# A change to a kernel

A Trainium2 kernel in raw Bass. Each change is traced through the code before it is run; then its result is given, and at the end why.

## The inputs

From the reference program:

~~~python
D_MODEL = 1024
BATCH = 1
SEQ = 1024
DEPTH = 2
DEC_BATCH = 8
DEC_SEQ = 8
PAST_LEN = 2048
PAGE_SIZE = 128
N_A = DEPTH // 2
N_B = DEPTH - N_A
D_RNN = D_MODEL
N_LRU_BLOCKS = 4
LRU_BW = D_RNN // N_LRU_BLOCKS
CONV_W = 4
C_GATE = 8.0
N_HEADS = 16
N_KV_HEADS = 4
HEAD_DIM = 64
GROUP = N_HEADS // N_KV_HEADS
WINDOW = 128
ATTN_BLOCK = WINDOW
N_BUCKETS = 32
MAX_DISTANCE = 128
D_FF = 3 * D_MODEL
FFN_CONV_W = 3
EPS = 1e-6
NEG_INF = -1e30
kernel_name = "yoco_rglru_swa_sink_convffn_step"
~~~

The reference program's inputs, by name, type and shape:

~~~text
x_prompt: float32 [1, 1024, 1024]
x_sample: float32 [8, 8, 1024]
state_lru_h: float32 [1, 8, 1024]
state_lru_conv: float32 [1, 8, 3, 1024]
state_ffn_conv: float32 [2, 8, 2, 3072]
cache_k_win: float32 [8, 128, 4, 64]
cache_v_win: float32 [8, 128, 4, 64]
a_norm: float32 [1, 1024]
a_w_in: float32 [1, 1024, 2048]
a_conv_w: float32 [1, 4, 1024]
a_conv_b: float32 [1, 1024]
a_gate_r_w: float32 [1, 4, 256, 256]
a_gate_r_b: float32 [1, 1024]
a_gate_i_w: float32 [1, 4, 256, 256]
a_gate_i_b: float32 [1, 1024]
a_lambda: float32 [1, 1024]
a_w_out: float32 [1, 1024, 1024]
kv_norm: float32 [1024]
w_kv: float32 [1024, 512]
b_kv: float32 [512]
k_norm: float32 [64]
b_norm: float32 [1, 1024]
w_q: float32 [1, 1024, 1024]
b_q: float32 [1, 1024]
q_norm: float32 [1, 64]
sinks: float32 [1, 16]
w_o: float32 [1, 1024, 1024]
b_o: float32 [1, 1024]
rel_bias: float32 [32, 16]
f_norm: float32 [2, 1024]
f_w_up: float32 [2, 1024, 6144]
f_conv_w: float32 [2, 3, 3072]
f_conv_b: float32 [2, 3072]
f_w_down: float32 [2, 3072, 1024]
~~~

## The kernel

This version passes the check below. Parts that the changes do not touch are left out, as marked.

~~~python
from contextlib import ExitStack
import numpy as np
import concourse.bass as bass
from concourse import mybir
P = 128
F32 = mybir.dt.float32
F32R = mybir.dt.float32r
ACT = mybir.ActivationFunctionType
ALU = mybir.AluOpType
AX_X = mybir.AxisListType.X
ds = bass.ds
D = 1024
# ... lines 13 to 16 left out
T = SEQ + NS
KD = D // P
LRU_BLOCKS = 4
CONV_W = 4
D_FF = 3 * D
FT = D_FF // P
FFN_W = 3
HEADS = 16
# ... lines 25 to 29 left out
BUCKETS = 32
# ... lines 31 to 34 left out
CHUNKS = [(0, 384), (384, 384), (768, 320)]
FB = 6
NFB = FT // FB
FV = 384
# ... lines 39 to 48 left out
NPROW = 48
# ... lines 50 to 56 left out
        self.eng, self.sem, self.at = eng, sem, 0
# ... lines 58 to 65 left out
def build(nc, A):
    with ExitStack() as ctx:
        def sem(name):
            return ctx.enter_context(nc.semaphore(name))
# ... lines 70 to 79 left out
        nhi = take("nhi", [P, KD, T], F32R)
        nlo = take("nlo", [P, KD, T], F32R)
# ... lines 82 to 87 left out
        convin = take("convin", [P, 1120], F32)
        y = take("y", [P, T], F32)
        rstd = take("rstd", [P, T], F32)
        t1 = take("t1", [P, T], F32)
        t2 = take("t2", [P, T], F32)
        pcol = take("pcol", [P, KD, NPROW + 4], F32)
# ... lines 94 to 119 left out
        bias = take("bias", [P, HEADS, 2 * WIN], F32)
# ... lines 121 to 148 left out
        pool_seq = sem("pool_seq")
        sq_done = sem("sq_done")
        sq_added = sem("sq_added")
        stat_ready = sem("stat_ready")
        stat_sqrt = sem("stat_sqrt")
# ... lines 154 to 159 stand in the diff
        conv_done = sem("conv_done")
        stash_done = sem("stash_done")
        gelu_done = sem("gelu_done")
        hhi_done = sem("hhi_done")
        hlo_done = sem("hlo_done")
# ... lines 165 to 181 left out
        strip_in = sem("strip_in")
# ... lines 183 to 196 left out
        hnorm = sem("hnorm")
# ... lines 198 to 211 left out
        strip_dram = nc.dram_tensor("strip", [HEADS * P * FV], F32, kind="Internal").ap()
        strip_in_sb = at("strip_in_sb", [BUCKETS + 1, FV + HEADS], F32, reg_h + (KD + 2) * T * 4)
        ksq = at("ksq", [P, T], F32, reg_h + (KD + 2) * T * 4 + 4 * 960)
        strip_sb2 = at("strip_sb2", [HEADS, FV], F32, reg_h + (KD + 2) * T * 4 + 4 * (FV + HEADS))
        def chunk(c):
            return ds(CHUNKS[c][0], CHUNKS[c][1])
        def bank(b, c):
            return ps[:, b, 0:CHUNKS[c][1]]
# ... lines 220 to 222 left out
        def gate_tiles(c, m):
            if m == 0:
                return t1[:, :], t2[:, :]
            if isinstance(c, int) and c == LRU_BLOCKS - 1:
                return tlast[:, 0, :], tlast[:, 1, :]
            return tuple(z[:, ds(2 * c + 2 + i, 1), :].rearrange("p o t -> p (o t)") for i in range(2))
        def requests(ap):
            return ap.rearrange("p (b t) -> p b t", b=DEC_B)
        def w_cols(w, col):
            return w.rearrange("(k p) n -> p k n", p=P)[:, :, ds(col, P)]
# ... lines 233 to 235 left out
        setup += [("x", tt, half) for tt in range(6, 9) for half in range(2)]
        setup += [("f", half) for half in range(2)]
        SET_BANK = [0, 1, 2, 3, 4, 5] + [0, 1, 2, 3, 4, 5] + [0, 1] + [2, 1, 4, 5, 2, 1] + [6, 7]
        SET_END = [6, 14, 20]
        SQ_ACT = [4, 6, 6]
# ... lines 241 to 246 stand in the diff
                return (ps[:, bank_no, 0:4 * NPROW].rearrange("p (k c) -> p k c", k=4), pcol[:, 4 * h:4 * h + 4, 0:NPROW])
            if job[0] == "f":
                h = job[1]
                return (ps[:, bank_no, 0:12 * NFROW].rearrange("p (k c) -> p k c", k=12),
                        fcol[:, 12 * h:12 * h + 12, :])
# ... lines 252 to 267 left out
        NSTEP = len(steps)
        STATE0 = [0, 8, 14]
        def state_jobs(layer):
# ... lines 271 to 276 left out
            for m in range(FT // 4):
# ... lines 278 to 281 left out
        def prep_jobs():
            jobs = []
            for m in range(4):
                outs = []
                for q in range(4):
                    blk, a = 2 * m + q // 2, q % 2
                    src = (t1, t2)[a]
# ... lines 289 to 304 left out
        def _(eng):
# ... lines 306 to 373 left out
            with nc.allow_non_contiguous_dma(reason="a few single elements"):
                eng.dma_start(sinkb[:, :], bass.AP(A["sinks"].tensor, 0, [[0, P], [1, HEADS]])).then_inc(sink_in, 16)
# ... lines 376 to 407 left out
            def attention_data():
# ... lines 409 to 434 left out
                eng.dma_start(A["k_win_p"][0].rearrange("w h d -> w (h d)"), kvrow[:, 0, :]).then_inc(win_out, 16)
                eng.dma_start(A["v_win_p"][0].rearrange("w h d -> w (h d)"), vt[:, NB - 1, :]).then_inc(win_out, 16)
# ... lines 437 to 469 left out
        def _(pe):
# ... lines 471 to 509 left out
            def unit(n, s, nk, mhi, mlo, before=None, stats_of=None):
# ... lines 511 to 515 left out
                for c in range(3):
                    piece(n, s, c, nk, mhi, mlo, before if stats_of is None else stats_between)
            def stats(v, c):
                if v == 0:
                    pe.wait_ge(sq_added, sum(SQ_ACT[:c + 1]))
                    pe.wait_ge(sq_dve, c + 1)
                else:
                    pe.wait_ge(sq_added, sq_base(v) + 22 + c)
# ... lines 524 to 526 left out
                last = pe.matmul(out, ones[:, :], t2[:, chunk(c)], start=True, stop=(v > 0))
                if v == 0:
                    last = pe.matmul(out, ones[:, :], convin[:, ds(384, CHUNKS[c][1])], start=False, stop=True)
                last.then_inc(stat_ready, 1)
            def first_pair(n, u, v, slots=None):
# ... lines 532 to 539 left out
                for c in range(3):
                    for s in range(2):
# ... lines 542 to 544 left out
                        piece(n, s, c, KD, nhi, nlo,
# ... lines 546 to 552 left out
                        elif (v, c, s) == (0, 0, 1):
                            pe.wait_ge(tr_act, SET_END[2] // 2)
                            pe.wait_ge(tr_dve, SET_END[2] // 2)
                        elif (v, c, s) == (0, 1, 1):
                            pe.wait_ge(stat_sqrt, 3)
# ... lines 558 to 565 stand in the diff
            set_up(SET_END[1] - 2, SET_END[1])
            pe.wait_ge(tr_act, SET_END[1] // 2)
            pe.wait_ge(tr_dve, SET_END[1] // 2)
            def lru_block(c, first=False):
                if first:
                    first_pair(0, 0, 0)
                else:
                    for s in range(2):
                        unit(4 * c, s, KD, nhi, nlo)
                for s in range(2):
                    unit(4 * c + 1, s, KD, nhi, nlo)
# ... lines 577 to 581 left out
            with pe.Fori(1, LRU_BLOCKS) as c:
# ... lines 583 to 587 left out
            for ks in (range(KD - 2), range(KD - 2, KD)):
                for s in range(2):
# ... lines 590 to 592 left out
                    for c in range(3):
                        if ks[0] == 0:
                            pe.wait_ge(bank_free[3 * s + c], N_OUT)
                        for k in ks:
# ... lines 597 to 600 left out
                            w, out = ds(k * P, P), bank(3 * s + c, c)
                            pe.matmul(out, whi[s][:, w], nhi[:, k, chunk(c)], start=(k == 0), stop=False)
                            pe.matmul(out, whi[s][:, w], nlo[:, k, chunk(c)], start=False, stop=False)
                            last = pe.matmul(out, wlo[s][:, w], nhi[:, k, chunk(c)], start=False, stop=(k == KD - 1))
                        if ks[0] > 0:
                            last.then_inc(bank_ready[3 * s + c], 1)
            with pe.Fori(1, KD // 2 - 1) as i:
                for s in range(2):
                    unit(N_OUT + i, s, KD, nhi, nlo)
# ... lines 610 to 635 left out
            def state_job(layer, m):
                if m == 0:
                    pe.wait_ge(stash_done, KD + (layer + 1) * FT)
# ... lines 639 to 656 left out
            def kv_slots(q):
                if q == 3:
                    pe.wait_ge(strip_in, 32)
# ... lines 660 to 707 left out
            for m in range(3, 6):
                pe.wait_ge(bank_free[m], N_O)
                if m == 4:
                    pe.wait_ge(hnorm, 2)
# ... lines 712 to 721 left out
            pe.wait_ge(hnorm, 2 + KD // 2)
            def scores(i):
                a, e, b = steps[i]
                h0 = HD * e
                if i == NSTEP // 2:
                    pe.wait_ge(hnorm, 2 + KD)
# ... lines 728 to 796 left out
            pe.wait_ge(sc_read, NSTEP)
            pe.wait_ge(pt_copied, NSTEP)
            pe.wait_ge(o_copied, NSTEP)
            unit(N_O, 0, KD, nhi, nlo, z_split(2))
            unit(N_O, 1, KD, nhi, nlo)
            with pe.Fori(1, KD // 2 - 1) as i:
                for s in range(2):
                    unit(N_O + i, s, KD, nhi, nlo)
            for s in range(2):
                unit(N_F1 - 1, s, KD, nhi, nlo, stats_of=3 if s == 1 else None)
# ... lines 807 to 822 left out
        def _(act):
            def set_up(first, end):
                for m in range(first, end, 2):
                    act.wait_ge(tr_ready, m + 1)
                    view, dst = job_out(setup[m], SET_BANK[m])
                    act.activation(dst, view, ACT.Copy).then_inc(tr_act, 1)
            def prep(n, s, cols, phase=""):
                act.wait_ge(raw_ready[s], raw_count_at(n, phase))
                wait(act, bank_ready[3 * s + 2], n)
                act.activation(whi[s][:, 0:cols], raw[s][:, 0:cols], ACT.Copy).then_inc(hi_ready[s], 1)
# ... lines 833 to 835 left out
            def square(v, k, c):
                act.wait_ge(sq_added, sq_base(v) + 3 * k + c - 2)
                act.activation(t1[:, chunk(c)], x[:, k, chunk(c)], ACT.Square).then_inc(sq_done, 1)
            def root(v, c):
                act.wait_ge(stat_ready, 3 * v + c + 1)
                act.activation(rstd[:, chunk(c)], bank(6 + c % 2, c), ACT.Sqrt, bias=epst[:, 0:1])\
# ... lines 842 to 851 stand in the diff
                            root(v, c + 1)
            def squares_in(c, ks):
                act.wait_ge(tr_act, SET_END[c] // 2)
                act.wait_ge(tr_dve, SET_END[c] // 2)
                for k in ks:
                    i = sum(SQ_ACT[:c]) + k
                    wait(act, sq_added, i - 1 if i >= 2 else 0)
                    act.activation(t1[:, ds((i % 2) * 384, CHUNKS[c][1])], x[:, k, chunk(c)], ACT.Square)\
                       .then_inc(sq_done, 1)
# ... lines 861 to 880 left out
            def evac_conv(s, n, hist, convs, stashes):
                gp, gs = sp_view(convin, hist)
                wait(act, conv_done, convs)
                wait(act, stash_done, stashes)
                for c in range(3):
                    act.wait_ge(bank_ready[3 * s + c], n + 1)
                    lo, w = CHUNKS[c]
                    b = 3 * s + c
                    if c == 2:
                        act.activation(gs[:, :, hist:], requests(ps[:, b, SEQ - lo:w]), ACT.Copy)
                        w = SEQ - lo
                    act.activation(gp[:, hist + lo:hist + lo + w], ps[:, b, 0:w], ACT.Copy).then_inc(bank_free[b], 1)
            def lru_block(c, last):
                for s in range(2):
# ... lines 895 to 897 left out
                    act.wait_ge(conv_done, 2 * kt + 2)
                    act.activation(xchi[:, s, :], y[:, :], ACT.Copy).then_inc(xc_hi, 1)
# ... lines 900 to 911 left out
                if last:
                    act.wait_ge(bank_ready[5], 4 * c + 2)
                    for k in range(KD - 2):
                        act.wait_ge(z_ready, k + 1)
                        act.activation(nhi[:, k, :], z[:, k, :], ACT.Copy).then_inc(z_hi, 1)
                for m in range(2):
                    n, kt = 4 * c + 2 + m, 2 * c + m
                    for s, t, col in zip(range(2), gate_tiles(c, m), (C_RB, C_IB)):
                        for ch in range(3):
# ... lines 921 to 923 left out
                            act.activation(t[:, chunk(ch)], bank(b, ch), ACT.Sigmoid,
                                           bias=pcol[:, ds(kt, 1), col]).then_inc(bank_free[b], 1)
                            if ch == 1:
                                prep(n + 1, s, 2 * P if m == 0 else KD * P)
                for m in range(2):
# ... lines 929 to 932 left out
                    act.activation(rstd[:, :], t, ACT.Tanh, scale=sp[:, 0, ds(kt, 1)]).then_inc(tanh_done, 1)
                    apart()
                    act.wait_ge(tanh_done, kt + 1)
                    act.activation(t, t, ACT.Exp, scale=sp[:, 1, ds(kt, 1)]).then_inc(a_ready, 1)
# ... lines 937 to 942 left out
            for k in range(KD - 2, KD):
                act.wait_ge(z_ready, k + 1)
                act.activation(nhi[:, k, :], z[:, k, :], ACT.Copy).then_inc(z_hi, 1)
            def residual(n, i, v, last_cols, phase, last=False, u=None):
                for s in range(2):
                    for c in range(3):
# ... lines 949 to 953 left out
                        act.wait_ge(sq_added, sq_base(v) + 6 * i + 3 * s + c - 2)
                        apart()
                        act.activation(t1[:, chunk(c)].rearrange("p (o t) -> p o t", o=1),
                                       x[:, ds(2 * i + s, 1), chunk(c)], ACT.Square).then_inc(sq_done, 1)
# ... lines 958 to 963 left out
            def ffn(layer, n0, v, phase):
                def block_(b, last):
                    nb = n0 + b * (FB + KD // 2)
                    def tile(j, next_cols):
# ... lines 968 to 971 left out
                        act.wait_ge(conv_done, 2 * (KD + f) + 2)
                        act.activation(y[:, :], y[:, :], ACT.Gelu_apprx_tanh).then_inc(gelu_done, 1)
                        for c in range(3):
                            act.wait_ge(bank_free[3 + c], n + 1)
                            apart()
                            act.activation(hhi[:, ds(j, 1), chunk(c)], y[:, chunk(c)].rearrange("p (o t) -> p o t", o=1),
                                           ACT.Copy).then_inc(hhi_done, 1)
# ... lines 979 to 987 left out
                    else:
                        with act.Fori(0, KD // 2 - 1) as i:
# ... lines 990 to 994 left out
                with act.Fori(0, NFB - 1) as b:
                    block_(b, False)
                block_(NFB - 1, True)
            def state_copy(layer, m):
                _, view, dst = state_jobs(layer)[m]
                act.wait_ge(fst_tr, STATE0[layer] + m + 1)
                act.activation(dst, view, ACT.Copy).then_inc(fst_cp, 1)
            def states_to_dram(layer):
                act.wait_ge(fst_cp, STATE0[layer + 1])
                act.dma_start(A["ffn_conv_p"][layer, 0], fout[0:2, :]).then_inc(states_out, 16)
                act.dma_start(A["ffn_conv_s"][layer].rearrange("b w d -> (b w) d"), fout[2:18, :])\
                   .then_inc(states_out, 16)
                if layer == 0:
                    for dst, lo, hi in ((A["lru_conv_p"][0, 0], 32, 35),
                                        (A["lru_conv_s"][0].rearrange("b w d -> (b w) d"), 0, 24),
                                        (A["lru_h_p"][0], 35, 36), (A["lru_h_s"][0], 24, 32)):
# ... lines 1011 to 1013 left out
            def head_roots(i):
                for c in range(3):
                    act.wait_ge(hmean, 3 * i + c + 1)
                    if c == 0:
                        act.wait_ge(hnorm, i)
                    act.activation(convin[:, chunk(c)], bank(6 + (3 * i + c) % 2, c), ACT.Sqrt, bias=epst[:, 0:1])\
                       .then_inc(hroot, 1)
            def kv_out(m, s, c):
                b = 3 * s + c
                dst = kf[:, s, chunk(c)] if m == 0 else (t1, t2)[s][:, chunk(c)]
                act.wait_ge(bank_ready[b], N_KV + m + 1)
                act.activation(dst, bank(b, c), ACT.Identity, bias=pcol[:, 2 * m + s, C_BKV:C_BKV + 1])\
                   .then_inc(bank_free[b], 1)
            act.wait_ge(strip_mm, 1)
            act.activation(strip_sb2[:, :], ps[0:HEADS, 7, 0:FV], ACT.Copy).then_inc(strip_cp, 1)
            for s in range(2):
                for c in range(3):
                    kv_out(0, s, c)
# ... lines 1032 to 1038 stand in the diff
            act.dma_start(strip_dram.rearrange("(h r v) -> h r v", h=HEADS, r=P), src).then_inc(strip_out, 16)
            head_roots(0)
            head_roots(1)
            def first_chunk(k):
                if k == 1:
                    for s in range(2):
                        kv_out(1, s, 1)
                elif k == 3:
                    state_copy(0, 0)
                    state_copy(0, 1)
                elif k == 5:
                    kv_out(1, 0, 2)
                    prep(N_Q, 0, KD * P, "q")
                elif k == 7:
# ... lines 1053 to 1070 left out
            def prep_out(ms):
                for m in ms:
                    if m % 2 == 0:
                        _, view, dst = jobs[m]
                        act.wait_ge(prep_tr, m + 1)
                        act.activation(dst, view, ACT.Copy).then_inc(prep_cp, 1)
# ... lines 1077 to 1111 left out
            for i in range(NSTEP):
# ... lines 1113 to 1118 left out
                if b < NB:
                    if b > 0:
                        act.activation(pt[:, 0, :], ps[:, 4, :], ACT.Copy)
                    act.activation(pt[:, 1, :], ps[:, 5, :], ACT.Copy).then_inc(pt_copied, 1)
                else:
                    act.activation(pt[:, 0, 0:256], ps[:, 4, 0:256], ACT.Copy)
                    act.activation(pt[0:DEC_T, 1, 0:256], ps[0:DEC_T, 5, 0:256], ACT.Copy).then_inc(pt_copied, 1)
            act.wait_ge(win_out, 16 * (4 + 2 * DEC_B))
            for k in range(KD):
                act.wait_ge(o_copied, NSTEP)
                act.activation(nhi[:, k, :], qz[:, k, :], ACT.Copy).then_inc(z_hi, 1)
            with act.Fori(0, KD // 2 - 1) as i:
# ... lines 1131 to 1137 left out
            for m in range(len(ends)):
                if m % 2 == 0:
                    act.wait_ge(tr_ready, NSET + m + 1)
                    view, dst = end_out(m)
                    act.activation(dst, view, ACT.Copy).then_inc(tr_act, 1)
            act.wait_ge(states_out, 16 * 8)
        @block.vector
        def _(dve):
# ... lines 1146 to 1157 left out
            def prep(n, s, cols):
                dve.wait_ge(hi_ready[s], n + 1)
                dve.tensor_tensor(wlo[s][:, 0:cols], raw[s][:, 0:cols], whi[s][:, 0:cols].bitcast(F32), ALU.subtract)\
                   .then_inc(lo_ready[s], 1)
            def recip(v, c):
                dve.wait_ge(stat_sqrt, 3 * v + c + 1)
                seq.mark(dve.reciprocal(rstd[:, chunk(c)], rstd[:, chunk(c)]))
            def norm(u, gain, v, chunks, between=None):
                if len(chunks) > 1:
                    for c in chunks:
                        norm(u, gain, v, [c], between)
# ... lines 1169 to 1192 stand in the diff
                dve.wait_ge(tr_act, SET_END[c] // 2)
                dve.wait_ge(tr_dve, SET_END[c] // 2)
                wait(dve, stat_ready, c)
                w = CHUNKS[c][1]
                part, total = convin[:, 0:w], convin[:, 384:384 + w]
                for k in range(SQ_ACT[c], KD):
                    seq.mark(dve.tensor_tensor(part if k > SQ_ACT[c] else total, x[:, k, chunk(c)], x[:, k, chunk(c)], ALU.mult))
                    seq.settle()
                    if k > SQ_ACT[c]:
                        ins = dve.tensor_tensor(total, total, part, ALU.add)
# ... lines 1203 to 1211 left out
            def first_chunk_in(k):
                if k == 0:
                    prep(0, 0, KD * P)
                elif k == 2:
                    squares_in(1)
                elif k == KD - 1:
# ... lines 1218 to 1228 left out
            seq.mark(dve.memset(convin[:, 0:CONV_W - 1], 0.0))
            lam = pcol[:, :, C_LAM]
            seq.mark(dve.tensor_scalar(spt[:, 2, :], lam, -1.0, 0.0, ALU.mult, ALU.max))
            seq.mark(dve.tensor_scalar(spt[:, 3, :], lam, 0.0, None, ALU.max))
            seq.settle()
            dve.tensor_tensor(spt[:, 0, :], spt[:, 2, :], spt[:, 3, :], ALU.add).then_inc(sp_ready, 1)
# ... lines 1235 to 1259 left out
            def conv(taps, hist, w, b, hists, free_banks, n, before):
# ... lines 1261 to 1266 left out
                for i in range(taps):
                    t = taps - 1 - i
                    for o, g, m in ((yp, gp[:, t:t + SEQ], "p"), (ys, gs[:, :, t:t + DEC_T], "s")):
# ... lines 1270 to 1275 left out
                        else:
                            ins.then_inc(conv_done, 1)
                    if i < taps - 1:
                        seq.settle()
            def lru_block(c, last, start):
# ... lines 1281 to 1294 left out
                for m in range(2):
# ... lines 1296 to 1298 left out
                    seq.mark(dve.tensor_tensor(y[:, :], xchi[:, m, :].bitcast(F32), xclo[:, m, :].bitcast(F32), ALU.add))
                    seq.settle()
                    dve.wait_ge(bank_free[5], n + 1)
                    seq.mark(dve.tensor_tensor(tb, tb, y[:, :], ALU.mult))
                    seq.settle()
                    dve.wait_ge(a_ready, kt + 1)
                    seq.mark(dve.tensor_tensor(y[:, :], ta, ta, ALU.mult))
                    seq.settle()
                    dve.scalar_tensor_tensor(y[:, :], y[:, :], 1.0, rstd[:, :], ALU.add, ALU.mult).then_inc(one_a2, 1)
                    first1, first2 = (requests(t[:, SEQ:T])[:, :, 0] for t in (ta, tb))
                    h0 = pcol[:, ds(kt, 1), C_SH:C_SH + DEC_B].rearrange("p o b -> p (o b)")
                    seq.mark(dve.tensor_tensor(h0a[:, :], first1, h0, ALU.mult))
                    seq.settle()
                    seq.mark(dve.tensor_scalar(first1, first1, 0.0, None, ALU.mult))
                    dve.wait_ge(root_ready, kt + 1)
                    seq.mark(dve.tensor_tensor(tb, tb, y[:, :], ALU.mult))
                    seq.settle()
                    seq.mark(dve.tensor_tensor(first2, first2, h0a[:, :], ALU.add))
                    seq.settle()
                    dve.tensor_tensor_scan(tb, ta, tb, 0.0, ALU.mult, ALU.add).then_inc(scan_done, 1)
                    if last:
                        dve.wait_ge(scan_done, kt + 1)
                        dve.wait_ge(z_ready, kt)
                        zt = z[:, ds(kt, 1), :].rearrange("p o t -> p (o t)")
                        dve.tensor_tensor(zt, zt, tb, ALU.mult).then_inc(z_ready, 1)
# ... lines 1324 to 1326 left out
            with dve.Fori(1, LRU_BLOCKS - 1) as c:
# ... lines 1328 to 1330 left out
            for k in range(KD - 2, KD):
                dve.wait_ge(z_ready, k + 1)
                dve.wait_ge(z_hi, k + 1)
                dve.wait_ge(hlast_done, KD)
                dve.tensor_tensor(nlo[:, k, :], z[:, k, :], nhi[:, k, :].bitcast(F32), ALU.subtract).then_inc(z_lo, 1)
            def residual(n, i, next_cols, bias_col=None, last=False, v=None, u=None, gain=None):
                for s in range(2):
# ... lines 1338 to 1343 stand in the diff
                        xt = x[:, ds(2 * i + s, 1), chunk(c)].rearrange("p o t -> p (o t)")
                        if bias_col is None:
                            ins = dve.tensor_tensor(xt, bank(b, c), xt, ALU.add)
                        else:
                            ins = dve.scalar_tensor_tensor(xt, bank(b, c), pcol[:, ds(2 * i + s, 1), bias_col], xt,
                                                           ALU.add, ALU.add)
                        ins.then_inc(bank_free[b], 1)
                    if not last and not (v is not None and s == 1):
                        prep(n + 1, s, next_cols)
            with dve.Fori(0, KD // 2 - 1) as i:
                residual(N_OUT + i, i, KD * P)
            residual(N_F0 - 1, KD // 2 - 1, KD * P, v=1, u=1, gain=C_FN)
            norm(1, C_FN, 1, [1, 2])
            FT_MARKS = 2 * (FFN_W - 1)
            def ffn(layer, n0):
                start = seq.at
                def block_(b):
                    nb = n0 + b * (FB + KD // 2)
                    def tile(j, next_cols):
                        n = nb + j
                        f = b * FB + j
                        g = layer * FT + f
                        seq.at = start + f * FT_MARKS
                        col = 20 * layer
                        conv(FFN_W, 2, lambda t: fcol[:, ds(f, 1), col + F_W + t], fcol[:, ds(f, 1), col + F_B],
                             KD + g + 1, (0, 1, 2), n, lambda: prep(n + 1, 0, next_cols))
                        dve.wait_ge(gelu_done, g + 1)
                        for c in range(3):
                            dve.wait_ge(bank_ready[3 + c], n + 1)
                            dve.tensor_tensor(y[:, chunk(c)], bank(3 + c, c), y[:, chunk(c)], ALU.mult)\
                               .then_inc(bank_free[3 + c], 1)
                        for c in range(3):
                            dve.wait_ge(bank_free[3 + c], n + 1)
                            dve.wait_ge(hhi_done, 3 * g + c + 1)
                            ht = hhi[:, ds(j, 1), chunk(c)].rearrange("p o t -> p (o t)").bitcast(F32)
                            lt = hlo[:, ds(j, 1), chunk(c)].rearrange("p o t -> p (o t)")
                            dve.tensor_tensor(lt, y[:, chunk(c)], ht, ALU.subtract).then_inc(hlo_done, 1)
# ... lines 1381 to 1383 left out
                    with dve.Fori(0, FB - 1) as j:
# ... lines 1385 to 1387 left out
                    with dve.Fori(0, KD // 2 - 1) as i:
                        residual(nd + i, i, FB * P)
                    return nd + KD // 2 - 1
                with dve.Fori(0, NFB - 1) as b:
                    residual(block_(b), KD // 2 - 1, KD * P)
                nd = block_(NFB - 1)
                seq.at = start + FT * FT_MARKS
                residual(nd, KD // 2 - 1, KD * P, last=(layer == 1), v=2 if layer == 0 else None, u=2,
                         gain=C_KVN)
            ffn(0, N_F0)
            dve.memset(strip_in_sb[BUCKETS:BUCKETS + 1, FV:FV + HEADS], 1.0).then_inc(strip_one, 1)
            norm(2, C_KVN, 2, [1, 2])
            def head_norm(i, tile_, gain):
                for c in range(3):
                    dve.wait_ge(hroot, 3 * i + c + 1)
                    seq.mark(dve.reciprocal(convin[:, chunk(c)], convin[:, chunk(c)]))
                seq.settle()
                dve.scalar_tensor_tensor(tile_, tile_, qkn[:, gain:gain + 1], convin[:, 0:T], ALU.mult, ALU.mult)\
                   .then_inc(hnorm, 1)
            for s in range(2):
                prep(N_KV + 1, s, KD * P)
# ... lines 1409 to 1414 stand in the diff
                norm(3, C_BN, None, [c], lambda k: prep(N_Q, 0, KD * P) if (c, k) == (0, 6) else None)
                if c == 0:
                    prep(N_Q, 1, KD * P)
            jobs = prep_jobs()
            for t in range(KD):
# ... lines 1420 to 1429 left out
            def before_exp(i):
# ... lines 1431 to 1442 left out
                if b < NB:
# ... lines 1444 to 1448 left out
                    dve.scalar_tensor_tensor(w, sc, SCALE, bs, ALU.mult, ALU.add).then_inc(sc_read, 1)
                else:
                    m = 2
                    w = pb[i % NPB][:, :, :].rearrange("p a b -> p (a b)")[:, 0:2 * LS].rearrange("p (h s) -> p h s", h=2)
                    for h in range(2):
                        ins = dve.scalar_tensor_tensor(w[:, h, :], ps[:, 2 * (i % 2), h * LS:(h + 1) * LS], SCALE,
                                                       sbias[:, g, :], ALU.mult, ALU.add)
# ... lines 1456 to 1468 left out
                dve.tensor_scalar(st[:, 1, 0:m], st[:, 0, 0:m], -1.0, None, ALU.mult).then_inc(max_ready, 1)
            def after_exp(i):
# ... lines 1471 to 1474 left out
                seq.mark(dve.tensor_tensor(st[:, 5, 0:m], st[:, 2, 0:m], st[:, 3, 0:m], ALU.add))
                seq.settle()
                dve.reciprocal(st[:, 6, 0:m], st[:, 5, 0:m]).then_inc(inv_ready, 1)
            def take_out(i):
                a, e, b = steps[i]
                h0 = HD * e
                dve.wait_ge(o_ready, i + 1)
                src = ps[h0:h0 + HD, 6 + i % 2, :]
                if b < NB:
                    dst = qz[h0:h0 + HD, 4 * a:4 * a + 4, b * WIN:(b + 1) * WIN]
                    dve.tensor_copy(dst, src.rearrange("p (j q) -> p j q", j=4)).then_inc(o_copied, 1)
                else:
                    dst = qz[h0:h0 + HD, 4 * a:4 * a + 4, SEQ:T].rearrange("p j (r t) -> p j r t", r=DEC_B)
                    dve.tensor_copy(dst, src[:, 0:32 * DEC_B].rearrange("p (r j t) -> p j r t", r=DEC_B, j=4))\
                       .then_inc(o_copied, 1)
            def request_queries(a):
                src = qz[:, 4 * a:4 * a + 4, SEQ:T].rearrange("p j (r t) -> p r j t", r=DEC_B)
                dst = rstd[:, 256 * a:256 * a + 256].rearrange("p (r j t) -> p r j t", r=DEC_B, j=4)
                dve.tensor_copy(dst, src).then_inc(qs_ready, 1)
            dve.wait_ge(hnorm, 2 + KD // 2)
            request_queries(0)
            dve.wait_ge(sink_in, 16 * 17)
            def last_query_tile(i):
                t = 2 + KD - 1
                if i < 3:
                    dve.wait_ge(hroot, 3 * t + i + 1)
                    seq.mark(dve.reciprocal(convin[:, chunk(i)], convin[:, chunk(i)]))
                elif i == 3:
                    seq.settle()
                    dve.scalar_tensor_tensor(qz[:, KD - 1, :], qz[:, KD - 1, :], qkn[:, 0:1], convin[:, 0:T],
                                             ALU.mult, ALU.mult).then_inc(hnorm, 1)
                elif i == 4:
                    dve.wait_ge(hnorm, 2 + KD)
                    request_queries(1)
            before_exp(0)
            for i in range(NSTEP):
                if i + 1 < NSTEP:
                    before_exp(i + 1)
# ... lines 1513 to 1520 stand in the diff
                dve.tensor_tensor(nlo[:, k, :], qz[:, k, :], nhi[:, k, :].bitcast(F32), ALU.subtract).then_inc(z_lo, 1)
            with dve.Fori(0, KD // 2 - 1) as i:
                residual(N_O + i, i, KD * P, bias_col=C_BO)
            residual(N_F1 - 1, KD // 2 - 1, KD * P, bias_col=C_BO, v=3, u=4, gain=C_FN + 1)
            norm(4, C_FN + 1, 3, [1, 2])
# ... lines 1526 to 1530 left out
                    dve.tensor_copy(dst, view).then_inc(tr_dve, 1)
        @block.gpsimd
        def _(pool):
            seq = Tally(pool, pool_seq)
            seq.mark(pool.memset(ident[:, :], 0.0))
# ... lines 1536 to 1551 stand in the diff
                if k == 0:
                    pool.tensor_copy(t2[:, chunk(c)], t).then_inc(sq_added, 1)
                else:
                    pool.wait_ge(sq_added, i)
                    pool.tensor_tensor(t2[:, chunk(c)], t2[:, chunk(c)], t, ALU.add).then_inc(sq_added, 1)
            pool.wait_ge(tr_act, n_set_act)
            pool.wait_ge(tr_dve, n_set_dve)
            def history(hist, src, convs, stashes):
                _, gs = sp_view(convin, hist)
                wait(pool, conv_done, convs)
                wait(pool, stash_done, stashes)
                pool.tensor_copy(gs[:, :, 0:hist], src.rearrange("p o (b w) -> p (o b) w", b=DEC_B))\
                    .then_inc(hist_ready, 1)
            def new_state(hist, dst_p, dst_s, b, n):
                gp, gs = sp_view(convin, hist)
                pool.wait_ge(bank_free[b], n + 1)
                pool.tensor_copy(dst_p, gp[:, SEQ:SEQ + hist].rearrange("p (o w) -> p o w", o=1))
                pool.tensor_copy(dst_s.rearrange("p o (b w) -> p (o b) w", b=DEC_B), gs[:, :, DEC_T:])\
                    .then_inc(stash_done, 1)
            def lru_block(c, last):
                for s in range(2):
                    kt = 2 * c + s
                    history(3, pcol[:, ds(kt, 1), C_SCONV:C_SCONV + 24], 2 * kt, kt)
                    pool.wait_ge(hist_ready, kt + 1)
                    new_state(3, lstash[:, ds(kt, 1), 32:35], lstash[:, ds(kt, 1), 0:24], 3 * s + 2, 4 * c)
                if last:
                    for k in range(KD - 2):
                        pool.wait_ge(z_hi, k + 1)
                        pool.tensor_tensor(nlo[:, k, :], z[:, k, :], nhi[:, k, :].bitcast(F32), ALU.subtract)\
                            .then_inc(z_lo_pool, 1)
                for m in range(2):
# ... lines 1583 to 1585 left out
                    if not last:
                        zt = z[:, ds(kt, 1), :].rearrange("p o t -> p (o t)")
                        pool.tensor_tensor(zt, zt, h, ALU.mult).then_inc(z_ready, 1)
                    pool.tensor_copy(lstash[:, ds(kt, 1), 35:36], h[:, SEQ - 1:SEQ].rearrange("p (o t) -> p o t", o=1))
                    pool.tensor_copy(lstash[:, ds(kt, 1), 24:32].rearrange("p o b -> p (o b)"),
                                     requests(h[:, SEQ:T])[:, :, DEC_T - 1]).then_inc(hlast_done, 1)
            lru_block(0, False)
            with pool.Fori(1, LRU_BLOCKS - 1) as c:
                lru_block(c, False)
            lru_block(LRU_BLOCKS - 1, True)
            def ffn(layer):
                base = layer * FT
                with pool.Fori(0, FT) as f:
                    g = base + f
                    history(2, fcol[:, ds(f, 1), 20 * layer + F_S:20 * layer + F_S + 16], 2 * (KD + g), KD + g)
                    _, gs = sp_view(convin, 2)
                    gp, _ = sp_view(convin, 2)
                    pool.wait_ge(conv_done, 2 * (KD + g) + 2)
                    pool.tensor_copy(fstash[:, ds(f, 1), 0:2], gp[:, SEQ:SEQ + 2].rearrange("p (o w) -> p o w", o=1))
                    pool.tensor_copy(fstash[:, ds(f, 1), 2:18].rearrange("p o (b w) -> p (o b) w", b=DEC_B),
# ... lines 1606 to 1616 stand in the diff
                inv = stat[:, 6, 4 * (i % NPB):4 * (i % NPB) + m].rearrange("p (j o) -> p j o", o=1)
                if b < NB:
                    w = pb[i % NPB][:, :, (0 if b > 0 else WIN):]
                else:
                    w = pb[i % NPB][:, :, :].rearrange("p a b -> p (a b)")[:, 0:2 * LS].rearrange("p (h s) -> p h s", h=2)
                pool.wait_ge(inv_ready, i + 1)
# ... lines 1623 to 1629 stand in the diff
def onehot_strip():
    dist = (2 * WIN - 1) - np.arange(FV)
    exact = BUCKETS // 2
    d = np.maximum(dist, 0)
    df = np.maximum(d, 1).astype(np.float32)
    large = exact + (np.log(df / exact) / np.float32(np.log(WIN / exact)) * (BUCKETS - exact)).astype(np.int32)
    bucket = np.where(d < exact, d, np.minimum(large, BUCKETS - 1))
    valid = (dist >= 0) & (dist < WIN)
    rows = np.zeros((BUCKETS + 1, FV), np.float32)
    rows[bucket[valid], np.arange(FV)[valid]] = 1.0
    rows[BUCKETS, ~valid] = NEG
# ... lines 1641 to 1646 left out
def kernel(**inputs):
# ... lines 1648 to 1652 left out
    arrays, A = {}, {}
    for name, a in [*inputs.items(), ("onehot", onehot_strip())]:
        a = _np.ascontiguousarray(a)
        arrays[f"in_{name}"] = a
        A[name] = nc.dram_tensor(f"in_{name}", a.shape, _mybir.dt.from_np(a.dtype), kind="ExternalInput").ap()
    for name, shape in _OUTS:
        A[name] = nc.dram_tensor(f"out_{name}", shape, _mybir.dt.float32, kind="ExternalOutput").ap()
    build(nc, A)
    r = _run(nc, [arrays], core_ids=[0])
    return tuple(r.results[0][f"out_{name}"] for name, _ in _OUTS)
~~~

## The check

Each version is built for the chip and then run in the instruction-level simulator with its race detector on. The run must end, and the outputs must be finite and agree with the reference within bounds. A version can fail by a data race, a semaphore race, a deadlock, NaN or inf, wrong values, a read of memory that it has not written, or a refusal by the build. The simulator fills memory that was never written with NaN and refuses most reads of bytes that still belong to an earlier tile.

## Change 1, to the kernel above

~~~diff
--- before.py
+++ after.py
@@ -154,6 +154,7 @@
         xn_mult = sem("xn_mult")
         xn_hi = sem("xn_hi")
         xn_lo = sem("xn_lo")
+        xn_lo_pool = sem("xn_lo_pool")
         sp_exp = sem("sp_exp")
         sp_ready = sem("sp_ready")
         hist_ready = sem("hist_ready")
@@ -241,6 +242,15 @@
         NSET = len(setup)
         def sq_base(v):
             return 0 if v == 0 else 24 * v - 24 + sum(SQ_ACT)
+        def lo_base(u):
+            return 0 if u == 0 else 3 * KD + 3 * KD // 2 * (u - 1)
+        def lo_base_pool(u):
+            return 3 * KD // 2 * (u - 1)
+        def norm_buffer(u, i):
+            w = CHUNKS[i // KD][1]
+            if u == 0 or i % 4 < 2:
+                return y[:, ds((i % 2) * 384, w)]
+            return convin[:, ds(8 + (i % 2) * 384, w)]
         def job_out(job, bank_no):
             if job[0] == "p":
                 h = job[1]
@@ -558,8 +568,11 @@
                             set_up(SET_END[2], NSET)
             def normed(u):
                 def before(c, k):
-                    if k % 2 == 0:
-                        pe.wait_ge(xn_lo, 24 * u + 8 * c + k + 2)
+                    if k % 2 == 0 and u == 0:
+                        pe.wait_ge(xn_lo, 8 * c + k + 2)
+                    elif k % 2 == 0:
+                        pe.wait_ge(xn_lo, lo_base(u) + 4 * c + k // 2 + 1)
+                        pe.wait_ge(xn_lo_pool, lo_base_pool(u) + 4 * c + k // 2 + 1)
                 return before
             set_up(0, SET_END[1] - 2)
             stats(0, 0)
@@ -842,10 +855,9 @@
                    .then_inc(stat_sqrt, 1)
             def norm_hi(u, v, chunks, between=None):
                 for c in chunks:
-                    w = CHUNKS[c][1]
                     for k in range(KD):
                         act.wait_ge(xn_mult, 24 * u + 8 * c + k + 1)
-                        act.activation(nhi[:, k, chunk(c)], y[:, ds((k % 2) * 384, w)], ACT.Copy).then_inc(xn_hi, 1)
+                        act.activation(nhi[:, k, chunk(c)], norm_buffer(u, 8 * c + k), ACT.Copy).then_inc(xn_hi, 1)
                         if between:
                             between(k)
                         if k == (3 if v else 5) and c < 2 and v is not None and (v, c) != (0, 0):
@@ -1032,7 +1044,8 @@
                 prep(N_KV + 1, s, KD * P)
                 act.wait_ge(bank_free[3 * s + 2], N_KV + 1)
                 if s == 0:
-                    act.wait_ge(xn_lo, 24 * 3)
+                    act.wait_ge(xn_lo, lo_base(3))
+                    act.wait_ge(xn_lo_pool, lo_base_pool(3))
                 act.activation((y, ksq)[s][:, :], kf[:, s, :], ACT.Square).then_inc(hsq, 1)
             act.wait_ge(strip_cp, 1)
             src = strip_sb2[:, :].rearrange("h (o v) -> h o v", o=1).broadcast_to([HEADS, P, FV])
@@ -1169,24 +1182,28 @@
                     return
                 if v and chunks[0] > 0:
                     recip(v, chunks[0])
-                order = [(c, k) for c in chunks for k in range(KD)]
-                for j in range(len(order) + 1):
-                    i = 8 * order[0][0] + j
-                    if j < len(order):
-                        c, k = order[j]
-                        if k == 0 and v is not None:
+                c = chunks[0]
+                for j in range(KD + 1):
+                    i = 8 * c + j
+                    if j < KD:
+                        if j == 0 and v is not None:
                             seq.settle()
-                        if i >= 2:
-                            dve.wait_ge(xn_lo, 24 * u + i - 1)
-                        dve.scalar_tensor_tensor(y[:, ds((k % 2) * 384, CHUNKS[c][1])], x[:, k, chunk(c)],
-                                                 pcol[:, k, gain:gain + 1], rstd[:, chunk(c)], ALU.mult, ALU.mult)\
+                        if u == 0 and i >= 2:
+                            dve.wait_ge(xn_lo, i - 1)
+                        elif u > 0 and i >= 4 and i % 2 == 0:
+                            dve.wait_ge(xn_lo, lo_base(u) + i // 2 - 1)
+                        elif u > 0 and i >= 4:
+                            dve.wait_ge(xn_lo_pool, lo_base_pool(u) + i // 2 - 1)
+                        dve.scalar_tensor_tensor(norm_buffer(u, i), x[:, j, chunk(c)],
+                                                 pcol[:, j, gain:gain + 1], rstd[:, chunk(c)], ALU.mult, ALU.mult)\
                            .then_inc(xn_mult, 1)
                     if j >= 1:
-                        c, k = order[j - 1]
-                        dve.wait_ge(xn_mult, 24 * u + i)
-                        dve.wait_ge(xn_hi, 24 * u + i)
-                        dve.tensor_tensor(nlo[:, k, chunk(c)], y[:, ds((k % 2) * 384, CHUNKS[c][1])],
-                                          nhi[:, k, chunk(c)].bitcast(F32), ALU.subtract).then_inc(xn_lo, 1)
+                        k = j - 1
+                        if u == 0 or k % 2 == 0:
+                            dve.wait_ge(xn_mult, 24 * u + i)
+                            dve.wait_ge(xn_hi, 24 * u + i)
+                            dve.tensor_tensor(nlo[:, k, chunk(c)], norm_buffer(u, i - 1),
+                                              nhi[:, k, chunk(c)].bitcast(F32), ALU.subtract).then_inc(xn_lo, 1)
                         if between:
                             between(k)
             def squares_in(c):
@@ -1338,6 +1355,11 @@
                     for c in range(3):
                         if v is not None and s == 1 and c == 2:
                             recip(v, 0)
+                            if v == 3:
+                                dve.wait_ge(hnorm, 2 + KD)
+                            else:
+                                dve.wait_ge(conv_done, 2 * (KD + (v - 1) * FT))
+                                dve.wait_ge(stash_done, KD + (v - 1) * FT)
                             norm(u, gain, v, [0], lambda k: prep(n + 1, 1, next_cols) if k == KD - 1 else None)
                         b = 3 * s + c
                         dve.wait_ge(bank_ready[b], n + 1)
@@ -1409,6 +1431,7 @@
             for s in range(2):
                 head_norm(s, kf[:, s, :], 1)
             dve.wait_ge(hmean, 3)
+            dve.wait_ge(hnorm, 2)
             for c in range(3):
                 for s in range(2):
                     dve.wait_ge(bank_ready[3 * s + c], N_Q)
@@ -1513,8 +1536,9 @@
                 after_exp(i)
                 if i >= 1:
                     last_query_tile(i - 1)
-                if i >= 1:
-                    take_out(i - 1)
+                if i >= 2:
+                    take_out(i - 2)
+            take_out(NSTEP - 2)
             take_out(NSTEP - 1)
             for k in range(KD):
                 dve.wait_ge(z_hi, KD + k + 1)
@@ -1536,16 +1560,34 @@
             seq.settle()
             pool.affine_select(out=ident[:, :], in_=ident[:, :], compare_op=ALU.not_equal, fill=1.0, base=0,
                                pattern=[[-1, P]], channel_multiplier=1).then_inc(const_ready, 1)
-            def sum_squares(v):
+            def add(v, k, c):
+                pool.wait_ge(sq_done, sq_base(v) + 3 * k + c + 1)
+                pool.wait_ge(sq_added, sq_base(v) + 3 * k + c - 2)
+                pool.tensor_tensor(t2[:, chunk(c)], t2[:, chunk(c)], t1[:, chunk(c)], ALU.add).then_inc(sq_added, 1)
+            def norm_lo(u, c):
+                for k in range(1, KD, 2):
+                    pool.wait_ge(xn_mult, 24 * u + 8 * c + k + 1)
+                    pool.wait_ge(xn_hi, 24 * u + 8 * c + k + 1)
+                    pool.tensor_tensor(nlo[:, k, chunk(c)], norm_buffer(u, 8 * c + k),
+                                       nhi[:, k, chunk(c)].bitcast(F32), ALU.subtract).then_inc(xn_lo_pool, 1)
+            def bias_table():
+                pool.dma_start(strip_in_sb[0:BUCKETS, FV:FV + HEADS], A["rel_bias"]).then_inc(strip_in, 16)
+                pool.dma_start(strip_in_sb[:, 0:FV], A["onehot"]).then_inc(strip_in, 16)
+            def sum_squares(v, u):
                 for c in range(3):
                     seq.mark(pool.memset(t2[:, chunk(c)], 0.0))
                 seq.settle()
-                with pool.Fori(0, KD) as k:
+                with pool.Fori(0, KD - 1) as k:
                     for c in range(3):
-                        pool.wait_ge(sq_done, sq_base(v) + 3 * k + c + 1)
-                        pool.wait_ge(sq_added, sq_base(v) + 3 * k + c - 2)
-                        pool.tensor_tensor(t2[:, chunk(c)], t2[:, chunk(c)], t1[:, chunk(c)], ALU.add)\
-                            .then_inc(sq_added, 1)
+                        add(v, k, c)
+                add(v, KD - 1, 0)
+                add(v, KD - 1, 1)
+                norm_lo(u, 0)
+                add(v, KD - 1, 2)
+                if v == 2:
+                    bias_table()
+                norm_lo(u, 1)
+                norm_lo(u, 2)
             for i, (c, k) in enumerate((c, k) for c in range(3) for k in range(SQ_ACT[c])):
                 t = t1[:, ds((i % 2) * 384, CHUNKS[c][1])]
                 pool.wait_ge(sq_done, i + 1)
@@ -1606,11 +1648,11 @@
                                      gs[:, :, DEC_T:]).then_inc(stash_done, 1)
             pool.wait_ge(z_ready, KD)
             pool.wait_ge(hlast_done, KD)
-            sum_squares(1)
+            sum_squares(1, 1)
             ffn(0)
-            sum_squares(2)
-            pool.dma_start(strip_in_sb[0:BUCKETS, FV:FV + HEADS], A["rel_bias"]).then_inc(strip_in, 16)
-            pool.dma_start(strip_in_sb[:, 0:FV], A["onehot"]).then_inc(strip_in, 16)
+            sum_squares(2, 2)
+            for c in range(3):
+                norm_lo(3, c)
             for i in range(NSTEP):
                 a, e, b = steps[i]
                 m = 4 if b < NB else 2
@@ -1623,7 +1665,7 @@
                 pool.tensor_tensor(w, w, inv.broadcast_to([P, m, w.shape[2]]), ALU.mult).then_inc(p_ready, 1)
             pool.wait_ge(z_hi, KD + 1)
             pool.wait_ge(o_copied, NSTEP)
-            sum_squares(3)
+            sum_squares(3, 4)
             pool.memset(convin[:, 0:FFN_W - 1], 0.0)
             pool.wait_ge(fst_cp, STATE0[1])
             ffn(1)
~~~

### Trace

1. Hunks in order.
 - New semaphore `xn_lo_pool`.
 - `lo_base`, `lo_base_pool`, `norm_buffer`: four buffers for u>0, two in `y` and two in `convin[8:392]`, `convin[392:776]`.
 - PE `normed`: waits on two counters.
 - ACT `norm_hi`: reads `norm_buffer`.
 - ACT k-head square: new totals before writing `y`.
 - DVE `norm`: for u>0 subtracts even k only, with new reuse waits.
 - DVE `residual`: waits on `hnorm`, or on `conv_done` and `stash_done`, before norm chunk 0.
 - DVE: `hnorm` wait before norm 3.
 - DVE: `take_out` one step later.
 - Pool: `add`, `norm_lo`, `bias_table`, reworked `sum_squares(v, u)`.
 - Pool calls: u=1, 2, 4 inside `sum_squares`, u=3 separately.

2. Counts. `lo_base` gives 0, 24, 36, 48, 60 for u=0..4: 24 DVE subtractions in u=0, then 12 per norm. `lo_base_pool(1)`=0, (2)=12, (3)=24, (4)=36, matching 12 per `norm_lo` round. PE at c=2, k=6 waits `lo_base(u)+12` and `lo_base_pool(u)+12`, the full totals. At c=0, k=0 it waits for one of each, the tiles k=0 and k=1. The counters agree.

3. Buffer reuse inside a norm. Item i uses slot i%4: 0 is `y[0:]`, 1 is `y[384:]`, 2 is `convin[8:]`, 3 is `convin[392:]`.
 - i=4 waits `lo_base+1`, the DVE subtraction of item 0. i=5 waits pool base+1, item 1. i=23 waits pool base+10, whose tenth odd item is 19.
 - Each subtraction follows `xn_hi` of its item, so ACT's read is covered as well. Width 384 fits each slot, and 776 is below 1120.
 - The inputs are SBUF F32 on DVE and Pool, which is legal.

4. Does the Pool order block? `norm_lo(u, 0)` sits between `add(v, 7, 1)` and `add(v, 7, 2)`. DVE runs norm chunk 0 before the residual of s=1, c=2, so Pool's norm work does not need the last add. `root(v,1)` needs add (7,1), already issued. `root(v,2)`, called in chunk 1 at k=3, needs add (7,2), which precedes `norm_lo(u,1)`. No cycle shows. `bias_table` still follows the last add of v=2.

5. Who used `convin` before each norm?
 - u=1: DVE waits `conv_done` 16 and `stash_done` 8, all eight LRU tiles.
 - u=2: 64 and 32, which adds the 24 FFN tiles.
 - u=3: `hnorm` 2 covers both head norms, and `hmean` 3 covers `y`.
 - u=4: `hnorm` 10.
 The entry side is ordered.

6. Who uses `convin` after each norm?
 - After u=2, `head_roots(0)` writes it. It needs `hmean` over squares, and the s=0 square waits `lo_base(3)` and `lo_base_pool(3)`, so every reader is done.
 - After u=3, the query roots follow means of query tiles; the deciding lines are left out.
 - After u=1 and u=4 the next writer is ACT `evac_conv` for the first FFN tile, with hist 2.

7. Question: is that evacuation ordered after the last subtractions? It writes `gp[:, hist + lo:hist + lo + w]`: columns 2:386 for c=0 and 386:770 for c=1. Item 22 (c=2, k=6) is in `convin[8:328]` and is read by DVE. Item 23 is in `convin[392:712]` and is read by Pool. Both ranges overlap the evacuation.
 - The waits are `conv_done` at `convs`, `stash_done` at `stashes`, and `bank_ready[3 * s + c]` at n+1. For the first tile the first two name earlier conv work, already reached before norm u=1 began.
 - `first_pair` runs chunk-major, `for c in range(3): for s in range(2)`. The c=0 piece needs only `xn_lo` lo_base+4 and `xn_lo_pool` +4, and c=1 needs +8. Neither covers the twelfth subtraction.

8. Timing of the end of u=1. DVE issues mult 22, then mult 23, then subtraction 22 once `xn_hi` 24+23 arrives. ACT runs hi 23 at about the same time as that subtraction. Hi 23 covers 320 elements, roughly 450 ns, and the DVE subtraction about 490 ns. Next in ACT's printed order comes the FFN tile. PE can finish chunk 0 while norm chunk 2 is still running, so `bank_ready[0]` may already be set. ACT then writes `convin[2:386]` while DVE may still be reading `convin[8:328]`. Pool starts subtraction 23 only after hi 23, and the c=1 evacuation has no wait for it either.

9. Could another line order it? Pool's `history` follows `norm_lo`, but ACT's evacuation is not shown waiting on `hist_ready`. ACT's own program order says nothing about DVE and Pool. In the older code the buffers were in `y`, whose next writer was DVE's own conv, so ACT needed no such wait. An ACT `prep(n+1, 0, ...)` waits `bank_ready[2]` and would imply the full counts if it came before the evacuation; the tile's opening lines are left out. Nothing in the diff adds an ACT wait on `xn_lo` or `xn_lo_pool` here. `evac_conv` itself consumes chunks as they arrive, which suits running before that prep.

10. `take_out(i - 2)`: output banks alternate `6 + i % 2`, and step i needs only step i-2 drained. DVE drains it in iteration i, before `before_exp(i+2)`, so the basic rotation can advance. The tail takes NSTEP-2 and NSTEP-1, so all outputs are copied. At i=2, though, `last_query_tile(1)` waits for a root of bank 6 before `take_out(0)`. Whether PE's mean for that chunk queues behind the copy of step 0 rests on lines left out. This is a secondary deadlock risk.

11. Weighing: values and counters inside each norm hold. The weak point is the exit of norms 1 and 4, where ACT overwrites `convin` with no printed ordering against the final DVE and Pool reads. Norm 1 meets it first, before the attention steps. The forecast is a data race on `convin`, with the bank 6 ordering as the lesser risk.

Verdict before the run: it fails with a data race (chance of passing: 30 in 100).

### Result

The version failed with a data race.

~~~text
RaceCondition: Single-core race (core 0)
WRITE(convin_60) without proper synchronization with prior op READ(convin_60) which is DVE instruction #362, but this WRITE is only synchronized with DVE instructions through #361.
Prior Instruction I-10387 : DVE TensorTensor wait:S[xn_hi]>=47 out=[dt.float32r@nlo_51_set+7296:[[8704, 128], [1, 320]]] in=[dt.float32@convin_60_set+8:[[1120, 128], [1, 320]], dt.float32@nhi_50_set+7296:[[8704, 128], [1, 320]]] op=AluOpType.subtract  update:S[xn_lo]++1
Current Instruction I-7965 : ACT Activation wait:S[bank_ready0]>=R[Activation_tmp_7962] out=[dt.float32@convin_60_set+2:[[1120, 128], [1, 384]]] in=[dt.float32@ps_set:[[4096, 128], [1, 384]], 0, 1, 0] func=ActivationFunctionType.Copy  update:S[bank_free0]++1
~~~

## Trying a fix

Step 7 already found this fault. `xn_hi` >= 47 is item 22 of u=1: DVE subtraction I-10387 reads `convin` from column 8. ACT's I-7965 writes columns 2:386 after `bank_ready0` alone. A repair needs both final subtraction counts before either FFN loop, also for u=4.

~~~diff
--- before.py
+++ after.py
@@ -1005,4 +1005,6 @@
                             for s in range(2):
                                 prep(nd + KD // 2, s, KD * P, phase)
+                act.wait_ge(xn_lo, lo_base(2 if layer == 0 else 5))
+                act.wait_ge(xn_lo_pool, lo_base_pool(2 if layer == 0 else 5))
                 with act.Fori(0, NFB - 1) as b:
                     block_(b, False)
~~~

The waits ask for 36 and 12 after norm 1, 72 and 48 after norm 4: exactly the DVE and Pool totals. Both finish without an FFN tile, and the message's sync through #361 suggests ACT's last `norm_hi` comes before the loop, so no cycle is likely. The remaining risk is a hidden deadlock: `last_query_tile(1)` now waits for a bank 6 root before `take_out(0)`. That order rests partly on left-out PE lines, so a pass is likely but not certain. Chance of passing: 73 in 100.

The patched version passed the check.

The pass confirms that the two waits remove the reported race; the patched version was not run on a chip. The patch cures the fault. "before either FFN loop" is stricter than the fault requires: the DVE count must be reached before the first tile's c=0 evacuation, and Pool's read of item 23 must be over before c=1, the only evacuation that overlaps it. So the Pool wait comes earlier than needed, and the patch gives up the overlap of the c=0 evacuation with Pool's subtraction 23. Whether left-out lines of the tile already order c=1 after that subtraction is not shown. "after `bank_ready0` alone" is too strong: `wait(act, conv_done, convs)` and the `stash_done` wait precede it. No run tested the waits for u=4 alone.

## Why change 1 failed

The rule comes from the message: a write to `convin` must be ordered after another engine's earlier read. The passing kernel kept these buffers in `y`, so `norm` did not read `convin`, and the evacuation had no such reader to wait for.

A chip would be exposed too: the Trainium skill's architecture overview says engines run in parallel and unsynchronized access to the same memory is a real hazard, so `nlo` could take wrong bytes (not run).

The trace in hindsight. The forecast was right. Step 7 decided it: it found the overlap and the chunk waits that stop short of the last subtraction. The order of DVE's work in step 8, with subtraction 22 after multiply 23, also holds and fits the message.

Step 6 is wrong to name `evac_conv` alone as the next writer of `convin` after norm 4: Pool's memset of `convin[:, 0:FFN_W - 1]` follows Pool's last `norm_lo`, and ACT's evacuation does not wait for it. It touches columns 0:2 and so no norm buffer. Step 6 also leaves out Pool's `history`, which writes the `gs` part of `convin` for the first FFN tile without waiting for ACT's evacuation of that tile.

Step 9 left open whether an ACT `prep` ahead of the evacuation supplies the order; its lines are left out, and the result shows that DVE's read stays unordered. Step 6 left the query roots after u=3 open, and step 10 a bank 6 deadlock. The patched version adds no wait before the query roots and keeps the change's order of `take_out`. It passed, which settles both for the check. The Pool half of step 8 is named by no message.

To carry over. When a scratch buffer moves into another tensor, find that tensor's next writers and check that each is ordered, by its own wait or through a chain of waits, after every read of the bytes it overwrites, on each engine; a matmul's ready count for an early chunk need not cover reads that belong to the last chunk.
